# A change to a kernel

A Trainium2 kernel in Tile. Each change is traced through the code before it is run; then its result is given, and at the end why.

## The inputs

From the reference program:

~~~python
D_MODEL = 1024
BATCH = 1
SEQ = 256
DEPTH = 1
N_Q_HEADS = 8
N_KV_HEADS = 2
HEAD_DIM = 64
WINDOW = 128
ATTN_BLOCK = WINDOW
ROPE_THETA = 10000.0
MLSTM_HEADS = 4
MLSTM_HEAD_DIM = 128
MLSTM_CHUNK = 64
CONV_WIDTH = 4
D_FF = -(-8 * D_MODEL // (3 * 256)) * 256
NORM_EPS = 1e-6
ATTN_Q_WIDTH = N_Q_HEADS * HEAD_DIM
ATTN_KV_WIDTH = N_KV_HEADS * HEAD_DIM
MLSTM_WIDTH = MLSTM_HEADS * MLSTM_HEAD_DIM
IN_SPLIT_SIZES = (ATTN_Q_WIDTH, ATTN_KV_WIDTH, ATTN_KV_WIDTH,
                  MLSTM_WIDTH, MLSTM_WIDTH, MLSTM_WIDTH, MLSTM_WIDTH,
                  MLSTM_HEADS, MLSTM_HEADS, D_MODEL, D_MODEL)
IN_WIDTH = sum(IN_SPLIT_SIZES)
MIX_A = D_MODEL // 2
MIX_B = D_MODEL - MIX_A
CHUNK = 128
A_GROUPS = 4
A_GROUP_DIM = MIX_A // A_GROUPS
B_HEAD_DIM = 64
B_HEADS = MIX_B // B_HEAD_DIM
LORA_W = 64
LORA_A = 64
LORA_G = 160
RWKV_COLS = 3 * MIX_B + LORA_W + LORA_A + LORA_G
IN_COLS = 2 * MIX_A + RWKV_COLS
ALPHA = (2 * DEPTH) ** 0.25
BETA = (8 * DEPTH) ** -0.25
def setup_inputs(seed=0):
    out = dict(first_inputs(seed))
    for name, value in second_inputs(seed + 1).items():
        if name != "x":
            out[name + "_2"] = value
    return out
def setup_inputs(seed=0):
    import zlib
    import numpy as np
    out = dict(_drawn_inputs(seed))
    spreads = {}
    factors = {'conv_b': 8.0,
     'attn_sinks': 8.0,
     'mlstm_norm_w': 3.187,
     'g_post_ffn': 2.826,
     'emb_ln_b_2': 2.793,
     'b_ada_2': 4.908,
     'sg_ln_g_2': 29.749,
     'sg_ln_b_2': 64.0,
     'b_s_2': 6.971,
     'w_up_2': 8.0,
     'a0_2': 8.0,
     'a_up_2': 2.899,
     'k_k_2': 23.105,
     'k_a_2': 7.474,
     'r_k_2': 2.978,
     'lnx_g_2': 27.967,
     'lnx_b_2': 64.0,
     'ln1_b_2': 2.819,
     'ln2_b_2': 2.906}
    for name, (base, spread) in spreads.items():
        noise = np.random.default_rng([zlib.crc32(name.encode()), seed]).standard_normal(out[name].shape)
        drawn = base * np.exp(spread * noise) if base else spread * noise
        out[name] = __import__('jax').numpy.asarray(drawn.astype(out[name].dtype))
    for name, factor in factors.items():
        out[name] = (out[name] * factor).astype(out[name].dtype)
    return out
~~~

## The kernel

This version passes the check below. Parts that the changes do not touch are left out, as marked.

~~~python
import math
from contextlib import ExitStack
import numpy as np
import concourse.bass as bass
import concourse.tile as tile
from concourse import mybir
F32 = mybir.dt.float32
F32R = mybir.dt.float32r
BF16 = mybir.dt.bfloat16
I32 = mybir.dt.int32
AF = mybir.ActivationFunctionType
ALU = mybir.AluOpType
AX = mybir.AxisListType
PSUM = bass.MemoryType.PSUM
DRAM = bass.MemoryType.DRAM
P = 128
D = 1024
T = 256
NB = 2
KT = D // P
# ... lines 21 to 29 left out
    plan = None
    def __init__(self, pool, **bufs):
        self.pool, self.bufs = pool, bufs
    def tile(self, shape, dt, name, tag=None):
        tag = tag or name
        t = self.pool.tile(shape, dt, tag=tag, name=name, bufs=self.bufs.get(tag, 1))
        if self.plan:
            self.plan.tile((id(self), tag), self.bufs.get(tag, 1), t.tensor.name)
        return t
GO = 0.0
# ... lines 40 to 51 left out
class Plan:
# ... lines 53 to 58 left out
        self.at, self.threads, self.thread, self.table, self.prefix = {}, [], None, None, {}
        self.busy, self.window, self.columns, self.cold, self.boost, self.level = [], 0, 0.0, False, None, None
    def add(self, rank, gen, need=None):
        self.threads.append(Thread(rank, gen, self.now, need))
# ... lines 63 to 74 left out
    def step(self, th, boost=False):
# ... lines 76 to 116 left out
    def choose(self, e):
        go = [(x, self.ready(x)) for x in self.wait[e] if not x.deps]
        go = [(x.rank, x.seq, t, x) for x, t in go if t <= self.now + (0.1 if e == "scalar" else 0.0)]
        if go:
            _, _, t, x = min(go, key=lambda g: g[:2])
# ... lines 122 to 131 left out
        return sum(n for _, n in self.busy)
    def tile(self, tag, n, name):
        if tag[1] in FREED:
            self.places.setdefault(tag, [0.0] * n)
            self.fresh[name] = tag, None, None
            return
        r = self.rings.setdefault(tag, [])
        self.fresh[name] = None, r[-n:] if tag[1] == "row" else r[-n:][:len(r) >= n], r[-1:]
        r.append(name)
    def drop(self, *tiles):
        for t in tiles:
            self.dead.add(t.tensor.name)
            self.release(t.tensor.name)
# ... lines 145 to 148 left out
    def rect(a):
        if a.space == DRAM:
            return a.tensor.name, 0, math.inf, 0, math.inf
        step, n = a.ap[0]
        lo, p = a.offset % step, a.offset // step
        return a.tensor.name, p, p + n, lo, lo + 1 + sum(max(0, s) * (n - 1) for s, n in list(a.ap)[1:])
    def issue(self, engine, op, args, kw, call):
# ... lines 156 to 160 left out
        x.engine, x.op, x.aps, x.kw, x.args = engine, op, aps, kw, args
# ... lines 162 to 173 left out
        before = set()
# ... lines 175 to 191 left out
        before = {y for y in before if y is not x and y.end is None}
# ... lines 193 to 199 left out
        self.wait[engine].append(x)
# ... lines 201 to 208 left out
        for _, tag in x.new:
# ... lines 210 to 227 left out
        aps, kw, op, engine = x.aps, x.kw, x.op, x.engine
# ... lines 229 to 242 left out
                    w = 4 * n * (0.3 if m <= 32 else 0.55 if kw.get("tile_position") else 1.0)
                    n = max(2.4 * m if kw.get("tile_position") else 4 * m, w)
# ... lines 245 to 309 left out
        self.plan, self.name, self.engine = plan, name, engine
# ... lines 311 to 320 left out
class Builder:
    def __init__(self, tc, io, out):
        self.tc, self.nc, self.io, self.out = tc, tc.nc, io, out
        self.plan = None
# ... lines 325 to 348 left out
        with self.tc.high_priority(offset=1):
# ... lines 350 to 360 left out
    def pssm(self, name="sm"):
        return self.ps.tile([P, 512], F32, tag="sm", name=name)
# ... lines 363 to 387 left out
    def sm(self, shape, name, dt=F32):
# ... lines 389 to 429 left out
    def vrows(self):
        return self.scr.tile([P, D], F32, tag="s4", name="vrows")[:, 0:P]
# ... lines 432 to 469 left out
    def ada_row(self, w, cv, idx, b_ada, row, g_row=None, how="pe"):
# ... lines 471 to 473 left out
            gr = self.rows.tile([P, D], F32, tag="row", name="grow")
# ... lines 475 to 491 left out
        return self.rows.tile([P, D], F32, tag="row", name=name)
    def brow(self, ap, w=D):
        row = self.rows.tile([P, D], F32, tag="row", name="brow")
        self.nc.gpsimd.dma_start(row[:, 0:w], ap.partition_broadcast(P))
        return row
    def setup(self):
# ... lines 498 to 504 left out
        nc.gpsimd.affine_select(out=self.ident, in_=self.ident, compare_op=ALU.is_equal, fill=0.0, base=0,
                                pattern=[[-1, P]], channel_multiplier=1)
# ... lines 507 to 561 left out
    def affine(self, g, b, sc, sh, name):
# ... lines 563 to 569 left out
        B = self.const.tile([P, KT], F32, name=name + "B")
        nc.vector.tensor_tensor(B, t, sh, op=ALU.add)
        return A, B
    def xn_tile(self):
        return self.scr.tile([P, D], F32, tag="s4", name="xn")
# ... lines 575 to 579 left out
    def main(self):
# ... lines 581 to 583 left out
        with tc.tile_pool(name="start", bufs=1) as pool:
# ... lines 585 to 661 left out
        self.plan.level = 5
# ... lines 663 to 682 left out
        self.plan.level = None
# ... lines 684 to 691 left out
    def stream(self, jobs):
        jobs = iter(jobs)
        queue, nxt = [], [next(jobs, None)]
        def fill():
            while nxt[0] and len(queue) < 2:
                _, _, _, ev, last = nxt[0]
# ... lines 698 to 721 left out
        self.plan.level = level
# ... lines 723 to 728 left out
        self.plan.level = None
# ... lines 730 to 733 left out
    def pair_jobs(self, ev, ws, xT, post, level=None):
        bank = []
# ... lines 736 to 830 left out
    def alpha_residual(self, ev, b, grow, each):
        nc = self.nc
        yield "gate." + ev
        for h in range(2):
# ... lines 835 to 837 left out
            t = self.scr.tile([P, 512], F32, tag="res", name="res")
# ... lines 839 to 842 left out
    def to_hT(self, xn, A, B, hT, b, ev):
        nc = self.nc
        hf = self.scr.tile([P, D], F32, tag="s4", name="hf")
        pss = []
        for q in range(2):
            x = xn(q)
            ps = self.pssm()
            for j in range(4):
                nc.tensor.transpose(ps[:, j * P:(j + 1) * P], x[:, j * P:(j + 1) * P], self.ident)
            pss.append(ps)
        yield GO
        for q, ps in enumerate(pss):
            for j in range(4):
                k = q * 4 + j
                o, i = hf[:, k * P:(k + 1) * P], ps[:, j * P:(j + 1) * P]
                if q == 0:
                    nc.vector.tensor_scalar(o, i, A[:, k:k + 1], B[:, k:k + 1], op0=ALU.mult, op1=ALU.add)
                else:
                    nc.scalar.activation(o, i, AF.Identity, scale=A[:, k:k + 1], bias=B[:, k:k + 1])
# ... lines 862 to 864 left out
            nc.scalar.copy(hi, h3)
# ... lines 866 to 868 left out
    def ln_apply(self, st, src):
# ... lines 870 to 875 left out
        def half(h):
# ... lines 877 to 879 left out
        return half
    def row_affine(self, gb, ev):
        for b in range(NB):
            for h in range(2):
                s = slice(h * 512, (h + 1) * 512)
                for i, op in enumerate((ALU.mult, ALU.add)):
# ... lines 886 to 888 left out
    def chain_rms(self, ev, b, hT, nxt):
# ... lines 890 to 894 left out
        xn = self.scr.tile([P, D], F32, tag="s4", name="xn")
        def half(h):
            s = slice(h * 512, (h + 1) * 512)
            nc.vector.tensor_scalar(xn[:, s], self.x[:, b, s], r, None, op0=ALU.mult)
            return xn[:, s]
        yield from self.to_hT(half, *self.aff[nxt], hT(), b, nxt)
        self.plan.drop(xn)
    def chain_ln(self, ev, b, residual, hT, nxt, gb):
# ... lines 903 to 905 left out
        half = self.ln_apply(st, x)
        if hT is None:
            yield
            for h in range(2):
                s = slice(h * 512, (h + 1) * 512)
                v = half(h)
                for i, op in enumerate((ALU.mult, ALU.add)):
# ... lines 913 to 918 left out
        yield from self.to_hT(half, *self.aff[nxt], hT(), b, nxt)
        if b == NB - 1:
            self.plan.add(5, self.row_affine(gb, nxt + ".x"), {"m2": "r1"}.get(nxt))
    def ada(self, jobs, pe=False):
# ... lines 923 to 925 left out
        def fetch(i):
            w, cv, c0, _ = slots[i][0]
# ... lines 928 to 935 left out
            raws.append(rv)
        for i in range(min(2, len(slots))):
            fetch(i)
        for i, ((w, cv, c0, finish), s) in enumerate(slots):
            raw = raws[i]
            if pe:
                if s == 0:
                    ps = self.ps.tile([P, 512], F32, tag="ad", name="ad")
                for q in range(4):
                    g, o = 32 * q, s // 2 * T
                    nc.tensor.matmul(ps[g:g + 32, o:o + T], lhsT=cv["rep"][:, s % 2 * 4 + q, :], rhs=raw[:, q, :],
                                     start=s % 2 == 0, stop=s % 2 == 1, tile_position=(0, g))
                yield GO
            else:
                if s == 0:
                    part = self.scr.tile([P, 512], F32, tag="part", name="part")
# ... lines 952 to 961 left out
            if s == 3:
                if pe:
                    part = self.scr.tile([P, 512], F32, tag="part", name="part")
                    nc.scalar.copy(part, ps)
# ... lines 966 to 968 left out
    def ada_vec(self, w, cv, idx, bias, col):
# ... lines 970 to 975 left out
        return [(w, cv, idx * D + h * 512, lambda part, one, h=h: finish(h, part, one)) for h in range(2)]
    def ada_gate(self, w, cv, idx, b_ada, ev, g_row=None):
        nc = self.nc
        row = self.new_row(ev)
        nc.gpsimd.dma_start(row, b_ada[0, idx * D:(idx + 1) * D].partition_broadcast(P))
# ... lines 981 to 983 left out
        def finish(h, part, one):
            pr = self.ps.tile([P, 512], F32, tag="ad", name="adr")
            nc.tensor.matmul(pr, lhsT=one, rhs=part, start=True, stop=True)
            s = slice(h * 512, (h + 1) * 512)
# ... lines 988 to 993 left out
        return [(w, cv, idx * D + h * 512, lambda part, one, h=h: finish(h, part, one)) for h in range(2)]
# ... lines 995 to 1006 left out
    def ffn_jobs(self, ev, wg, g0, wu, u0, hT, lag):
# ... lines 1008 to 1019 left out
        def tok(b, acc):
            def steps():
                h2 = act(*acc)
                yield
                ps = self.pssm()
# ... lines 1025 to 1036 left out
        for f in range(4, FT, 2):
            ws = [(w, c + (f + i) * P) for w, c in ((wg, g0), (wu, u0)) for i in range(2)]
            jobs += self.pair_jobs(ev, ws, hT, lambda pg, pu, f=f: feat(f, pg, pu))
# ... lines 1040 to 1060 left out
    def planned(self, mT, close):
# ... lines 1062 to 1083 left out
        with tc.tile_pool(name="ffn1", bufs=1) as pool:
# ... lines 1085 to 1096 left out
        with tc.tile_pool(name="mix2", bufs=1) as pool:
# ... lines 1098 to 1105 left out
        with tc.tile_pool(name="ffn2", bufs=1) as pool:
# ... lines 1107 to 1112 left out
    def rope_tables(self):
        nc, io = self.nc, self.io
        c = self.const
        posi = self.scr.tile([2, P], I32, tag="s4", name="posi")
        nc.gpsimd.dma_start(posi, io["positions"][0].rearrange("(a b) -> a b", b=P))
        posf = self.scr.tile([2, P], F32, tag="s4", name="posf")
        nc.vector.tensor_copy(posf, posi)
        ps = self.pssm()
# ... lines 1121 to 1126 left out
        ang = self.scr.tile([P, D], F32, tag="s4", name="ang")
        k = self.scr.tile([P, D], F32, tag="s4", name="angk")
        W = NB * 32
# ... lines 1130 to 1148 left out
    def rope(self, out, src, tab, b, nh, perm):
        nc = self.nc
        s = src.rearrange("p (h d) -> p h d", d=64)
        cos = tab[:, 1, b, :].unsqueeze(1).broadcast_to([P, nh, 32])
        sin = tab[:, 0, b, :].unsqueeze(1).broadcast_to([P, nh, 32])
        rt = self.scr.tile([P, 4, 8, 32], F32, tag="s4", name="rt")
# ... lines 1155 to 1168 left out
    def attention(self, qps, kvps):
# ... lines 1170 to 1173 left out
        for b in range(NB):
            qr = ph.tile([P, 512], F32, tag="t2", name="qr")
            kr = ph.tile([P, P], F32, tag="kr", name="kr")
            qkv = self.scr.tile([P, D], F32, tag="s4", name="qkv")
            nc.scalar.copy(qkv[:, 0:512], qps[b])
            nc.scalar.copy(qkv[:, 512:512 + P], kvps[b][:, 0:P])
            nc.scalar.copy(va[:, b, :], kvps[b][:, P:2 * P])
            self.rope(qr, qkv[:, 0:512], self.scq, b, 8, True)
            self.rope(kr, qkv[:, 512:512 + P], self.sc, b, 2, False)
            pq = self.pssm()
            for j in range(4):
                nc.tensor.transpose(pq[:, j * P:(j + 1) * P], qr[:, j * P:(j + 1) * P], self.ident)
            nc.scalar.copy(qT[:, :, b * P:(b + 1) * P], pq.rearrange("p (j t) -> p j t", j=4))
            pk = self.pssm()
            nc.tensor.transpose(pk[:, 0:P], kr, self.ident)
            nc.scalar.copy(kT[:, b * P:(b + 1) * P], pk[:, 0:P])
        yT = [ph.tile([P, 4, T], F32R, name="yaT" + s) for s in ("_hi", "_lo")]
        for b in range(NB):
# ... lines 1192 to 1196 left out
            tq = slice(b * P, (b + 1) * P)
            for i in range(4 // hp):
                pg = [self.pssm() for _ in range(2)]
                for u in range(hp):
                    for g in range(2):
                        r = slice(64 * g, 64 * g + 64)
                        nc.tensor.matmul(pg[g][:, u * nk:(u + 1) * nk], lhsT=qT[r, i * hp + u, tq], rhs=kT[r, 0:nk],
                                         start=True, stop=True)
                for g in range(2):
                    nc.vector.tensor_tensor(s[:, g * 4 + i * hp:g * 4 + (i + 1) * hp, :],
                                            pg[g].rearrange("p (h k) -> p h k", h=hp),
                                            am.unsqueeze(1).broadcast_to([P, hp, nk]), op=ALU.add)
            mx = self.sm([P, 8], "att_mx")
            nc.vector.tensor_reduce(mx, s, AX.X, ALU.max)
# ... lines 1211 to 1227 left out
            po = self.pssm()
            for kt in range(b + 1):
                pT = self.scr.tile([P, 2, 512], F32, tag="s4", name="pT")
                for g in range(2):
                    pt = self.pssm()
                    for j in range(4):
                        nc.tensor.transpose(pt[:, j * P:(j + 1) * P], s[:, g * 4 + j, kt * P:(kt + 1) * P], self.ident)
                    nc.scalar.copy(pT[:, g, :], pt)
                for g in range(2):
                    nc.tensor.matmul(po[64 * g:64 * g + 64, :], lhsT=va[:, kt, 64 * g:64 * g + 64], rhs=pT[:, g, :],
                                     start=kt == 0, stop=kt == b, tile_position=(0, 64 * g))
            p3 = po.rearrange("p (j t) -> p j t", j=4)
            hi, lo = (y[:, :, b * P:(b + 1) * P] for y in yT)
            nc.scalar.copy(hi, p3)
            nc.vector.tensor_tensor(lo, p3, hi.bitcast(F32), op=ALU.subtract)
# ... lines 1243 to 1257 left out
    def mlstm_gates(self, ps):
        nc, ph = self.nc, self.ph
        space = [self.rows.tile([P, 4, T], F32, tag="row", name="grows") for _ in range(2)]
        place = {}
        def row(n, p=4, w=T):
# ... lines 1263 to 1275 left out
        ones, zero = (t[0:4].broadcast_to([4, P]) for t in (self.one, self.zero))
        b, c, M = row("b"), row("c"), row("M")
        h = [slice(0, P), slice(P, T)]
# ... lines 1279 to 1282 left out
        nc.vector.tensor_tensor_scan(M[:, h[0]], zero, c[:, h[0]], 0.0, op0=ALU.add, op1=ALU.max)
        nc.vector.tensor_tensor(m0, M[:, P - 1:P], b[:, P - 1:P], op=ALU.add)
        nc.vector.tensor_tensor_scan(M[:, h[1]], zero, c[:, h[1]], m0, op0=ALU.add, op1=ALU.max)
# ... lines 1286 to 1292 left out
        pc = self.pssm()
        for i, src in enumerate((c[:, h[0]], cx, c[:, h[1]], em[:, h[0]], em[:, h[1]])):
# ... lines 1295 to 1297 left out
        bounce = self.dram.tile([1, 4 * T], F32, name="bounce")
        nc.gpsimd.dma_start(bounce[0].rearrange("(h t) -> h t", h=4), nM)
        dm = self.scr.tile([P, 4, T], F32, tag="s4", name="dm")
# ... lines 1301 to 1304 left out
        nc.vector.tensor_tensor(d4, d4, self.tmask.unsqueeze(1).broadcast_to([P, 8, P]), op=ALU.add)
        return (dm[:, :, 0:P], om, dm[:, :, P:T]), cols
    def mlstm(self, qk, vx, nM, cols, so):
# ... lines 1308 to 1310 left out
        for h in range(4):
# ... lines 1312 to 1315 left out
            pS = self.pssm()
# ... lines 1317 to 1320 left out
            sws.append(sw)
        yT = [ph.tile([P, 4, T], F32R, name="ymT" + s) for s in ("_hi", "_lo")]
        for b in range(NB):
            pn = [self.pssm(), self.pssm()]
# ... lines 1325 to 1359 left out
            pt = self.pssm()
# ... lines 1361 to 1369 left out
    def mixer1_consts(self):
# ... lines 1371 to 1373 left out
        nc.gpsimd.affine_select(out=self.amask[:, 0:P], in_=self.amask[:, 0:P], compare_op=ALU.is_gt, fill=NEG,
                                base=0, pattern=[[1, P]], channel_multiplier=-1)
        nc.gpsimd.affine_select(out=self.amask[:, P:T], in_=self.amask[:, P:T], compare_op=ALU.is_ge, fill=NEG,
                                base=0, pattern=[[-1, P]], channel_multiplier=1)
        self.tmask = c.tile([P, P], F32, name="tmask")
        nc.gpsimd.memset(self.tmask, 0.0)
        nc.gpsimd.affine_select(out=self.tmask, in_=self.tmask, compare_op=ALU.is_ge, fill=NEG,
                                base=0, pattern=[[1, P]], channel_multiplier=-1)
# ... lines 1382 to 1387 left out
        self.one = c.tile([64, 1], F32, name="one")
        nc.vector.memset(self.one, 1.0)
        self.zero = c.tile([64, 1], F32, name="zero")
        nc.vector.memset(self.zero, 0.0)
        self.nwh = c.tile([P, 4], F32, name="nwh")
        nc.vector.tensor_scalar(self.nwh, self.c1["nw"], 0.5, None, op0=ALU.mult)
    def mixer1(self, hT, first):
# ... lines 1395 to 1419 left out
        for b in range(NB):
            nc.scalar.copy(vx[:, b, :, 0:P], pv[b].rearrange("p (h d) -> p h d", h=4))
        po = self.tokmajor(w, 2304, hT)
        so = self.rows.tile([P, NB, 512], F32, tag="row", name="so")
# ... lines 1424 to 1431 left out
        for q in range(4):
# ... lines 1433 to 1442 left out
            for i in range(2):
                f = q * 2 + i
                ps = self.psmm()
                for u, (s, y) in enumerate(((sa, yaT), (sb, ymT))):
# ... lines 1447 to 1458 left out
    def mixer2_consts(self):
        nc, io, c = self.nc, self.io, self.const
        mk = lambda n, w: c.tile([P, w], F32, name=n)
        r1 = self.new_row("lora1")
        self.wl, self.gl = r1[:, 0:512], r1[:, 512:D]
# ... lines 1464 to 1466 left out
        ws = self.scr.tile([P, D], F32, tag="s4", name="w_s")[:, 0:512].rearrange("p (g s) -> p g s", g=4)
        nc.gpsimd.dma_start(ws, io["w_s_2"][0].rearrange("g t s -> t g s"))
        omu = mk("omu", 15)
        nc.vector.tensor_scalar(omu[:, 0:14], self.c2["mu"], -1.0, 1.0, op0=ALU.mult, op1=ALU.add)
        nc.vector.tensor_scalar(omu[:, 14:15], self.c2["mu2"], -1.0, 1.0, op0=ALU.mult, op1=ALU.add)
        mu = mk("mu", 15)
        nc.vector.tensor_copy(mu[:, 0:14], self.c2["mu"])
        nc.vector.tensor_copy(mu[:, 14:15], self.c2["mu2"])
        self.mu, self.omu = mu, omu
        hv = mk("halves", 12)
        nc.vector.tensor_scalar(hv[:, 0:4], self.c2["w0"], 0.5, None, op0=ALU.mult)
        nc.vector.tensor_scalar(hv[:, 4:8], self.c2["a0"], 0.5, None, op0=ALU.mult)
        nc.vector.tensor_scalar(hv[:, 8:12], self.c2["k_a"], 0.5, None, op0=ALU.mult)
        self.w0h, self.a0h, self.kah = hv[:, 0:4], hv[:, 4:8], hv[:, 8:12]
        self.oka = mk("oka", 4)
        nc.vector.tensor_scalar(self.oka, self.kah, -1.0, 1.0, op0=ALU.mult, op1=ALU.add)
        yield
        self.bones = mk("bones", P)
        nc.vector.memset(self.bones, 0.0)
        nc.vector.memset(self.bones[0:64, 0:64], 1.0)
        nc.vector.memset(self.bones[64:128, 64:128], 1.0)
        nc.gpsimd.affine_select(out=ws, in_=ws, compare_op=ALU.is_ge, fill=0.0, base=0,
                                pattern=[[0, 4], [-1, P]], channel_multiplier=1)
        sel2 = lambda out, op, base0, pat, cm: [nc.gpsimd.affine_select(
            out=out[h * 64:(h + 1) * 64], in_=out[h * 64:(h + 1) * 64], compare_op=op, fill=0.0, base=base0,
            pattern=pat, channel_multiplier=cm) for h in range(2)]
        self.gmask = c.tile([P, 2, 64], F32, name="gmask")
        nc.gpsimd.memset(self.gmask, 1.0)
        for i in range(2):
            sel2(self.gmask[:, i, :], ALU.is_ge, i - 1, [[1, 64]], -1)
# ... lines 1497 to 1523 stand in the diff
        nc.vector.memset(self.kdec, -0.5 * math.exp(-0.5))
    def shift(self, out, ps, i, n=P):
        nc = self.nc
        self.plan.level = 2
        nc.scalar.activation(out, ps, AF.Identity, scale=self.omu[0:n, i:i + 1])
        nc.vector.scalar_tensor_tensor(out[:, 1:T], ps[:, 0:T - 1], self.mu[0:n, i:i + 1], out[:, 1:T],
                                       op0=ALU.mult, op1=ALU.add)
        self.plan.level = None
    def ht(self, name, shape=(2, T), dt=F32):
        return self.ph.tile([P] + list(shape), dt, tag="h", name=name)
    def it(self, name, shape=(2, T)):
        return self.ph.tile([P] + list(shape), F32, tag="h", name=name)
    def lowrank_jobs(self, w, hT, lr):
        nc = self.nc
        def first(sl):
            ps = self.psmm()
            yield from self.feat(ps, 0, sl, hT)
            h1 = self.ht("lr1")
            xw, tw = h1[:, 0, :], h1[0:64, 1, :]
            self.shift(xw, ps[:, 0:T], 12)
            nc.scalar.activation(tw, xw[0:64], AF.Tanh)
            lr.extend((xw, tw))
            self.plan.drop(ps)
        def gate(i, n, sl):
            ps = self.psmm()
            yield from self.feat(ps, 0, sl, hT, n)
            if n == P:
                lr.append(self.ht("lr2"))
# ... lines 1552 to 1560 left out
    def rkv_jobs(self, w, u, hT, e, names):
        jobs = []
        for n in names:
            base, mi = {"r": (1024, 0), "k": (1536, 4), "v": (2048, 8)}[n]
# ... lines 1565 to 1570 left out
            jobs += self.pair_jobs(None, [(w, base + (2 * u + i) * P) for i in range(2)], hT, post)
        return jobs
    def rwkv_pre(self, e, u, lr):
# ... lines 1574 to 1579 left out
        pw, pa = self.pssm(), self.pssm()
        cols = lambda i, f: (slice(f * P, (f + 1) * P), slice(i * T, (i + 1) * T))
        for i, f in enumerate(F):
            fs, o = cols(i, f)
            nc.tensor.matmul(pw[:, o], lhsT=self.wl[0:64, fs], rhs=tw, start=True, stop=True)
            nc.tensor.matmul(pa[:, o], lhsT=self.wl[64:128, fs], rhs=xw[64:128], start=True, stop=True)
        for i, f in enumerate(F):
            fs, o = cols(i, f)
            nc.scalar.activation(th_w[:, i, :], pw[:, o], AF.Tanh, scale=0.5, bias=self.w0h[:, f:f + 1])
            nc.scalar.activation(al[:, i, :], pa[:, o], AF.Tanh, scale=0.5, bias=self.a0h[:, f:f + 1])
        self.plan.drop(pw, pa)
        yield GO
        pg = self.pssm()
        for i, f in enumerate(F):
# ... lines 1594 to 1596 left out
        nc.scalar.copy(gT.rearrange("p f t -> p (f t)"), pg)
        self.plan.drop(pg)
        lr.append(u)
# ... lines 1600 to 1602 left out
        yield GO
# ... lines 1604 to 1612 left out
        nc.vector.tensor_tensor(cum, cum, mid.unsqueeze(2).broadcast_to([P, 8, 64]), op=ALU.subtract)
# ... lines 1614 to 1626 left out
        for i, f in enumerate(F):
# ... lines 1628 to 1630 left out
        for i, f in enumerate(F):
# ... lines 1632 to 1635 left out
        for i, f in enumerate(F):
# ... lines 1637 to 1643 left out
        for i, f in enumerate(F):
# ... lines 1645 to 1647 left out
        ar, bk = ([self.ht(n, d) for i in range(2)] for n, d in (("ar", (2, 4, 64)), ("bk", (4, 2, 64))))
        for i in range(2):
            nc.vector.scalar_tensor_tensor(ar[i][:, 0], PP[:, 4 * i:4 * i + 4, 0:64], -1.0, c4(kk, i),
                                           op0=ALU.mult, op1=ALU.mult)
            nc.vector.tensor_tensor(ar[i][:, 1], PP[:, 4 * i:4 * i + 4, 1:65], c4(rT, i), op=ALU.mult)
# ... lines 1653 to 1655 left out
        for i in range(2):
            for j, t in enumerate((kf, kk)):
                nc.vector.tensor_tensor(bk[i][:, :, j, :], c4(t, i), cum[:, 4 * i:4 * i + 4, :], op=ALU.mult)
        self.plan.drop(rT, al, cum, PP, kk, kf)
        e.update(u=u, gT=gT, ss=ss, ar=ar, bk=bk, D=Dc)
    def head_rsqrt(self, sq, op, add, scale=None):
        nc = self.nc
        pc = self.pssm()
# ... lines 1664 to 1676 left out
        nc.scalar.copy(rx, r.unsqueeze(2).broadcast_to([P, 8, 64]))
        yield GO
        pn = self.pssm()
# ... lines 1680 to 1685 left out
    def rwkv_tok(self, e):
# ... lines 1687 to 1689 left out
        pb = self.pssm()
        for i in range(2):
            nc.tensor.matmul(pb[:, i * T:(i + 1) * T], lhsT=self.bones, rhs=e["ss"][:, i, :], start=True, stop=True)
        e["bv"] = self.ht("bv")
        nc.vector.tensor_tensor(flat(e["bv"]), pb, flat(e["v"]), op=ALU.mult)
        self.plan.drop(e["ss"], pb)
        yield GO
        RB, W = e["RB"], [self.ht("W", (4, P)) for _ in range(4)]
        ZA = [self.ht("ZA", (4, P)) for _ in range(2)]
        e.update(W=W, ZA=ZA)
        pt = self.pssm()
        for i in range(2):
            for b in range(NB):
                o = (2 * i + b) * P
                nc.tensor.transpose(pt[:, o:o + P], e["ar"][i][:, 0, 2 * b:2 * b + 2, :], self.ident)
        for i in range(2):
            nc.scalar.copy(ZA[i][:, :, 64:P], pt[:, i * T:(i + 1) * T].rearrange("p (g d) -> p g d", d=64))
        self.plan.drop(pt)
        yield GO
        for i in range(2):
            pt = self.pssm()
            for c in range(4):
                nc.tensor.transpose(pt[0:64, c * P:(c + 1) * P], e["v"][:, i, c * 64:(c + 1) * 64], self.ident)
            for q in range(2):
                nc.scalar.copy(W[2 * i + q][0:64, :, 0:64].rearrange("p (b h) d -> p b h d", b=2),
                               pt[0:64].rearrange("p (b q h d) -> p q b h d", b=2, q=2, h=2)[:, q])
            self.plan.drop(pt)
            yield GO
        for i in range(2):
            pt = self.pssm()
            for c in range(4):
                nc.tensor.transpose(pt[:, c * P:(c + 1) * P], e["bk"][i][:, c], self.ident)
            nc.scalar.copy(RB[:, 8 * i:8 * i + 8, 1, :], pt.rearrange("p (g d) -> p g d", d=64))
            self.plan.drop(pt)
            yield GO
        self.plan.drop(e["v"], *e["bk"])
    def rwkv_gram(self, e):
        nc, ph = self.nc, self.ph
# ... lines 1728 to 1734 stand in the diff
            for c in range(4):
                for h in range(2):
                    r = slice(64 * h, 64 * h + 64)
                    nc.tensor.matmul(pvs[h][:, c], lhsT=bk[i][r, c], rhs=ar[i][r, :, c, :], start=True, stop=True,
                                     tile_position=(64 * h, 0))
            yield GO
            for h, (pg, pv) in enumerate(zip(pgs, pvs)):
                for m, dst in enumerate((GA[i].rearrange("p (b h c) t -> p h b c t", b=2, h=2)[:, h],
                                         RB[:, 8 * i:8 * i + 8, 0, :].rearrange("p (b c h) t -> p h b c t", b=2, h=2)[:, h])):
                    nc.vector.tensor_tensor(dst, pv[:, :, m, :].rearrange("p (b c) t -> p b c t", b=2),
                                            self.gmask[:, m].unsqueeze(1).unsqueeze(1).broadcast_to([P, 2, 2, 64]),
# ... lines 1746 to 1788 stand in the diff
        nc = self.nc
        mm = nc.tensor.matmul
        GA, W, ZA = (e[n] for n in ("GA", "W", "ZA"))
        pz = self.pssm()
        z3 = pz.rearrange("p (s t) -> p s t", t=64)
        for s in range(8):
            for c in range(2):
                mm(z3[64 * c:64 * c + 64, s, :], lhsT=GA[s // 4][0:64, 2 * (s % 4) + c, :],
                   rhs=W[s // 4 * 2 + c][0:64, s % 4, 0:64], start=True, stop=True, tile_position=(0, 64 * c))
        for i in range(2):
            nc.vector.tensor_copy(ZA[i][:, :, 0:64], z3[:, 4 * i:4 * i + 4, :])
        self.plan.drop(pz, *GA)
        self.plan.set("z%d" % e["u"])
        yield
# ... lines 1803 to 1812 stand in the diff
                for k in range(2):
                    for j, (l, r) in enumerate(pairs):
                        c = (k + j) % 2
                        q = slice(64 * c, 64 * c + 64)
# ... lines 1817 to 1831 stand in the diff
            p3 = ps.rearrange("p (h t) -> p h t", t=64)
            for h in range(8):
                for c in range(2):
                    if step == 0:
                        mm(p3[hi[c], h, 0:32], lhsT=LT[lo[c], h, 32:64], rhs=Xf[lo[c], h, 0:32], start=True, stop=True,
                           tile_position=(64 * c, 64 * c + 32))
                    else:
                        mm(p3[lo[c], h, 32:64], lhsT=Pm[hi[c], h, 0:32], rhs=XT[hi[c], h, 32:64], start=True, stop=True,
                           tile_position=(64 * c + 32, 64 * c))
            for c in range(2):
                if step == 0:
                    nc.scalar.copy(Pm[hi[c], :, 0:32], p3[hi[c], :, 0:32])
                else:
                    nc.scalar.copy(XT[lo[c], :, 32:64], p3[lo[c], :, 32:64])
            self.plan.drop(ps)
            yield
        self.plan.drop(Pm, Xf, LT)
    def rwkv_state(self, e):
        nc = self.nc
        mm = nc.tensor.matmul
        yield "z%d" % e["u"]
        RB, W, XT, ZA, ar = (e[n] for n in ("RB", "W", "XT", "ZA", "ar"))
        half = [slice(0, 64), slice(64, 128)]
        for i in range(2):
            pvs = [self.pssm() for _ in half]
            v3 = [pv.rearrange("p (g t) -> p g t", t=P) for pv in pvs]
            for g in range(4):
                for k, q in enumerate(half):
                    mm(v3[k][64:P, g, :], lhsT=XT[q, 4 * i + g, :], rhs=ZA[i][q, g, :], start=True, stop=True,
                       tile_position=(64 * k, 64))
            nc.scalar.copy(W[2 * i][64:P], v3[0][64:P])
            nc.vector.tensor_copy(W[2 * i + 1][64:P], v3[1][64:P])
            self.plan.drop(*pvs)
            yield GO
        self.plan.drop(XT, *ZA)
        F, M, G = self.it("F", (2, 3, 64)), self.it("M", (2, 2, 64)), self.it("G", (3, 2, 64))
        D = e["D"].rearrange("p (i c) -> p i c", i=2)
        w = lambda i, c, h: W[2 * i + c % 2][:, 2 * (c // 2) + h, :]
        rb = lambda i, c, h: RB[:, 8 * i + 2 * c + h]
        pu = self.pssm()
        u4 = pu[:, 0:384].rearrange("p (c i t) -> p c i t", c=3, i=2)
        first = True
        for c in range(3):
            for i in range(2):
                for h in range(2):
                    mm(u4[half[h], c, i, :], lhsT=rb(i, c, h)[:, 1, :], rhs=w(i, c, h)[:, 0:64], start=first,
                       stop=c == 0, tile_position=(0, 64 * h), skip_group_check=True)
                first = False
        yield GO
        nc.vector.tensor_tensor(G[:, 0], u4[:, 0], D[:, :, 0].unsqueeze(2).broadcast_to([P, 2, 64]), op=ALU.mult)
        for i in range(2):
            pf = self.pssm()
            f4 = pf[:, 0:384].rearrange("p (c m t) -> p c m t", c=3, m=2)
            for c in range(1, 4):
                for h in range(2):
                    n = 2 if c < 3 else 1
                    mm(f4[half[h], c - 1, 0:n, :], lhsT=w(i, c, h)[64:P, 64:P], rhs=rb(i, c, h)[64:P, 0:n, :],
                       start=True, stop=True, tile_position=(64, 64 * h))
            nc.vector.tensor_tensor(M[:, i], f4[:, 0:2, 1, :], self.id64.unsqueeze(1).broadcast_to([P, 2, 64]), op=ALU.add)
            nc.vector.tensor_tensor(F[:, i], f4[:, :, 0, :], ar[i][:, 1, 1:4, :], op=ALU.add)
            self.plan.drop(pf)
            yield GO
        self.plan.drop(*ar)
        py = self.pssm()
        y4 = py.rearrange("p (i c t) -> p i c t", i=2, c=4)
        first = True
        for c in range(4):
            for i in range(2):
                for h in range(2):
                    mm(y4[half[h], i, c, :], lhsT=w(i, c, h)[:, 0:64], rhs=rb(i, c, h)[:, 0, :], start=first,
                       stop=c == 0, tile_position=(0, 64 * h), skip_group_check=True)
                first = False
        yield GO
        for c in range(1, 4):
            if c < 3:
                for i in range(2):
                    for h in range(2):
                        r = half[h]
                        mm(u4[r, c, i, :], lhsT=M[r, i, c - 1, :], rhs=G[r, c - 1, i, :], start=False, stop=True,
                           tile_position=(64 * h, 64 * h), skip_group_check=True)
                nc.vector.tensor_tensor(G[:, c], u4[:, c], D[:, :, c].unsqueeze(2).broadcast_to([P, 2, 64]), op=ALU.mult)
            for i in range(2):
                for h in range(2):
                    r = half[h]
                    mm(y4[r, i, c, :], lhsT=G[r, c - 1, i, :], rhs=F[r, i, c - 1, :], start=False, stop=True,
                       tile_position=(64 * h, 64 * h), skip_group_check=True)
            yield GO
        e["y"] = y = self.it("y")
        nc.scalar.copy(y.rearrange("p i t -> p (i t)"), py)
        self.plan.drop(M, F, G, RB, pu, py, *W)
        yield
    def rwkv_out(self, e, mT):
# ... lines 1924 to 1926 left out
        pm = self.pssm()
# ... lines 1928 to 1931 left out
        sq = self.it("ysq")
# ... lines 1933 to 1939 left out
        for i in range(2):
# ... lines 1941 to 1945 left out
            nc.scalar.copy(mT[0][:, 4 + f, :], y[:, i, :])
# ... lines 1947 to 1949 left out
    def gelu2(self, src, out, t=None):
        nc = self.nc
        if t is None:
            t = self.scr.tile([P, 512], F32, tag="res", name="gl_t")
# ... lines 1954 to 1960 left out
    def gmlp(self, g, mT):
        nc, io = self.nc, self.io
        row = self.new_row("sgrow")
        gr, br = row[:, 0:512], row[:, 512:D]
# ... lines 1965 to 1982 left out
        for q in range(2):
            yield "pu%d" % q
            u2 = self.scr.tile([P, 512], F32, tag="res", name="gl_t")
# ... lines 1986 to 1992 left out
            sg = self.scr.tile([P, 512], F32, tag="res", name="sg")
            nc.vector.tensor_tensor(sg.rearrange("p (f b t) -> p f b t", f=2, b=NB), ps.rearrange("p (f b t) -> p f b t", f=2, b=NB),
                                    self.bs[:, 2 * q:2 * q + 2, :].unsqueeze(2).broadcast_to([P, 2, NB, P]), op=ALU.add)
# ... lines 1996 to 2004 left out
    def mixer2_jobs(self, ev, hT):
        w = self.io["w_in_2"][0]
        g, es, lr = self.m2 = {}, [{}, {}], []
        def value(b, acc):
            if b == 0:
                g["vv"] = self.scr.tile([P, NB, 512], F32, tag="s4", name="vv")
            self.nc.scalar.copy(g["vv"][:, b, :], acc[0])
# ... lines 2012 to 2028 left out
    def lora2(self):
# ... lines 2030 to 2032 left out
        self.bs = r2[:, 512:D].rearrange("p (g t) -> p g t", g=4)
        self.nc.gpsimd.dma_start(r2[:, 512:D], io["b_s_2"][0].rearrange("g t -> (g t)").partition_broadcast(P))
# ... lines 2035 to 2037 left out
    def mixer2(self):
# ... lines 2039 to 2051 left out
        for u, e in enumerate(es):
# ... lines 2053 to 2059 left out
def build(tc, io, out):
    with ExitStack() as ctx:
# ... lines 2062 to 2066 left out
        k.scr = pool("scr", s4=4, part=1, res=2, junk=1)
# ... lines 2068 to 2070 left out
        k.dram = Pool(ctx.enter_context(tc.tile_pool(name="dram", bufs=1, space=DRAM)))
# ... lines 2072 to 2124 left out
def kernel(**inputs):
# ... lines 2126 to 2129 left out
    for name in _INS:
        a = np.ascontiguousarray(inputs[name])
        arrays[f"in_{name}_dram"] = a
        io[name] = nc.dram_tensor(f"in_{name}_dram", a.shape, mybir.dt.from_np(a.dtype), kind="ExternalInput").ap()
    out = nc.dram_tensor("out_0_dram", (1, T, D), F32, kind="ExternalOutput").ap()
# ... lines 2135 to 2138 left out
~~~

## The check

Each version is built for the chip and then run in the instruction-level simulator with its race detector on. The run must end, and the outputs must be finite and agree with the reference within bounds. A version can fail by a data race, a semaphore race, a deadlock, NaN or inf, wrong values, a read of memory that it has not written, or a refusal by the build. The simulator fills memory that was never written with NaN and refuses most reads of bytes that still belong to an earlier tile. Tile gives a tile its slot at its first write; tiles of one tag take their slots in the order in which the code first writes them, while other ready work may be reordered; a deadlock over slots is found when the kernel is built. The race detector takes semaphore waits and drains, with what follows from them, as order. Queue order serves between TensorE's matmuls and transposes, except in the row-tile case below; on another engine it does not order a compute instruction's write after an earlier compute instruction's read, whatever the distance. It also counts as data races, when nothing orders them, two engines on one PSUM bank and 32-partition quadrant, reads included; two matmuls from different row tiles of one tiling mode into one bank and quadrant; and two Pool instructions in which different Q7 cores both read or both write the same 16 partitions, the cores being counted from each operand's start partition. A wait on an engine's compute instruction covers its earlier compute instructions. Most reads of SBUF or PSUM bytes last written under another tensor's name are refused, padding included.

## Change 1, to the kernel above

~~~diff
--- before.py
+++ after.py
@@ -1497,27 +1497,40 @@
         self.id64 = c.tile([P, 64], F32, name="id64")
         nc.gpsimd.memset(self.id64, 1.0)
         sel2(self.id64, ALU.is_equal, 0, [[-1, 64]], 1)
-        self.half = c.tile([P, 64], F32, name="half")
-        nc.gpsimd.memset(self.half, 0.0)
-        m3 = self.half.rearrange("p (j r) -> p j r", r=32)
-        nc.gpsimd.memset(m3[:, :, 16:32], 1.0)
-        sel2(m3, ALU.is_ge, 0, [[-32, 2], [0, 32]], 1)
-        sel2(m3, ALU.is_ge, 15, [[32, 2], [0, 32]], -1)
-        zero = self.scr.tile([P, D], F32, tag="s4", name="zero")
-        nc.gpsimd.memset(zero[:, 0:520], 0.0)
-        self.images = []
-        for u in range(2):
-            ims = [self.dram.tile([P, 520], F32, name="image%d%d" % (u, i)) for i in range(3)]
-            for im in ims[0:2]:
-                nc.gpsimd.dma_start(im, zero[:, 0:520])
-            self.images.append(ims)
+        self.halves = []
+        for n in (8, 16):
+            half = c.tile([P, 64], F32, name="half%d" % n)
+            nc.gpsimd.memset(half, 0.0)
+            m3 = half.rearrange("p (j r) -> p j r", r=2 * n)
+            nc.gpsimd.memset(m3[:, :, n:2 * n], 1.0)
+            sel2(m3, ALU.is_ge, 0, [[-2 * n, 32 // n], [0, 2 * n]], 1)
+            sel2(m3, ALU.is_ge, n - 1, [[2 * n, 32 // n], [0, 2 * n]], -1)
+            self.halves.append(half)
+        yield
+        self.tri8 = mk("tri8", 64)
+        nc.gpsimd.memset(self.tri8, 1.0)
+        t3 = self.tri8.rearrange("p (j r) -> p j r", r=8)
+        sel2(t3, ALU.is_ge, 0, [[-8, 8], [0, 8]], 1)
+        sel2(t3, ALU.is_ge, -1, [[8, 8], [1, 8]], -1)
+        self.blk8 = mk("blk8", 8)
+        nc.gpsimd.memset(self.blk8, 1.0)
+        sel2(self.blk8, ALU.is_ge, 0, [[-8, 8]], 1)
+        sel2(self.blk8, ALU.is_ge, 7, [[8, 8]], -1)
+        self.pos8 = mk("pos8", 8)
+        nc.vector.tensor_reduce(self.pos8, self.id64.rearrange("p (b i) -> p i b", i=8), AX.X, ALU.add)
+        self.bones8 = mk("bones8", P)
+        nc.gpsimd.memset(self.bones8, 1.0)
+        b3 = self.bones8.rearrange("p (j r) -> p j r", r=8)
+        for base, step, cm in ((0, -8, 1), (7, 8, -1)):
+            nc.gpsimd.affine_select(out=b3, in_=b3, compare_op=ALU.is_ge, fill=0.0, base=base,
+                                    pattern=[[step, 16], [0, 8]], channel_multiplier=cm)
         yield
         pw = self.pssm()
         for g in range(4):
             nc.tensor.transpose(pw[:, g * P:(g + 1) * P], ws[:, g, :], self.ident)
         self.wsT = c.tile([P, 4, P], F32, name="wsT")
         nc.scalar.copy(self.wsT.rearrange("p g t -> p (g t)"), pw)
-        self.plan.drop(zero, ws, pw)
+        self.plan.drop(ws, pw)
         two = mk("two", 2)
         self.fhalf, self.kdec = two[:, 0:1], two[:, 1:2]
         nc.vector.memset(self.fhalf, 0.5)
@@ -1728,7 +1741,18 @@
         ar, bk = e["ar"], e["bk"]
         e["RB"] = RB = self.act.tile([P, 16, 2, 64], F32, tag="hT", name="RB")
         e["GA"] = GA = [self.ht("GA", (8, 64)) for _ in range(2)]
-        e["im"] = self.images[e["u"]]
+        pl = self.pssm()
+        p3 = pl.rearrange("p (g t) -> p g t", t=64)
+        for i in range(2):
+            for b in range(2):
+                for q in range(2):
+                    for h in range(2):
+                        c = 2 * b + (q + h) % 2
+                        r, o = slice(64 * h, 64 * h + 64), 64 * (c % 2)
+                        nc.tensor.matmul(p3[o:o + 64, 4 * i + 2 * b + h, :], lhsT=bk[i][r, c, 1, :], rhs=ar[i][r, 0, c, :],
+                                         start=True, stop=True, tile_position=(64 * h, o))
+        self.plan.add(2 + 0.5 * e["u"], self.rwkv_base(e, pl))
+        yield GO
         for i in range(2):
             pgs = [self.pssm() for _ in range(2)]
             pvs = [pg.rearrange("p (c m t) -> p c m t", c=4, m=2) for pg in pgs]
@@ -1746,43 +1770,49 @@
                                             op=ALU.mult)
                 self.plan.drop(pg)
                 yield GO
-            im = e["im"][2]
-            nc.sync.dma_start(bass.AP(im.tensor, im.offset + 8 * i * 4160, [[64, 64], [4160, 8], [1, 64]]),
-                                GA[i][64:P])
         self.plan.set("gram%d" % e["u"])
-        e["L"], e["X"], e["XT"] = self.it("L", (8, 64)), self.it("X", (8, 64)), self.it("XT", (8, 64))
-        self.plan.add(1, self.rwkv_base(e))
         yield GO
-    def diag(self, img):
-        return bass.AP(img.tensor, img.offset, [[1040, 64], [64, 16], [1, 16]])
-    def image(self, img, c):
-        return bass.AP(img.tensor, img.offset + c * 4160, [[64, 64], [8320, 8], [1, 64]])
-    def from_image(self, eng, t, img):
-        for c in range(2):
-            eng.dma_start(t[64 * c:64 * c + 64], self.image(img, c))
-    def rwkv_base(self, e):
-        nc = self.nc
-        quad = self.scr.tile([P, 4, 256], F32, tag="s4", name="base")
-        Z, X, XbT = (quad[0:64, i, :].rearrange("p (i j) -> p i j", i=16) for i in range(3))
-        nc.gpsimd.memset(quad[0:64, 1, :], 0.0)
-        nc.gpsimd.memset(quad[0:64, 1, 0:256:17], 1.0)
-        nc.sync.dma_start(Z, self.diag(e["im"][2]))
-        self.from_image(nc.sync, e["L"], e["im"][2])
+    def rwkv_base(self, e, pl):
+        nc = self.nc
+        e["L"], e["X"], e["XT"] = L, X, XT = self.it("L", (8, 64)), self.it("X", (8, 64)), self.it("XT", (8, 64))
+        w = self.scr.tile([P, D], F32, tag="s4", name="base")
+        Ld, E = (w[:, 0:512].rearrange("p (h t) -> p h t", h=8) for _ in range(2))
+        cmp, Xc, t3 = (w[:, 512 + 64 * i:576 + 64 * i].rearrange("p (h i) -> p h i", h=8) for i in range(3))
+        p3 = pl.rearrange("p (h t) -> p h t", h=8)
+        over = lambda t: t.unsqueeze(1).broadcast_to([P, 8, t.shape[-1]])
+        nc.vector.tensor_tensor(Ld, p3, over(self.tri8), op=ALU.mult)
+        nc.scalar.copy(L, p3)
+        self.plan.drop(pl)
+        nc.vector.tensor_reduce(cmp, Ld.rearrange("p h (b i) -> p h i b", i=8), AX.X, ALU.add)
+        nc.vector.tensor_tensor(cmp, cmp, over(self.pos8), op=ALU.add)
+        nc.vector.tensor_tensor(w[:, 0:512].rearrange("p (m j) -> p m j", j=8),
+                                w[:, 512:576].unsqueeze(2).broadcast_to([P, 64, 8]),
+                                self.pos8.unsqueeze(1).broadcast_to([P, 64, 8]), op=ALU.mult)
+        pb = self.pssm()
+        nc.tensor.matmul(pb, lhsT=self.bones8, rhs=w[:, 0:512], start=True, stop=True)
+        nc.scalar.copy(w[:, 0:512], pb)
+        self.plan.drop(pb)
+        nc.vector.tensor_copy(Xc, over(self.pos8))
+        e["Ls"] = [self.it("Lh", (8, 64)) for _ in range(2)]
+        for t, half in zip(e["Ls"], self.halves):
+            nc.vector.tensor_tensor(t, L, over(half), op=ALU.mult)
+        B = w[:, 0:512].rearrange("p (h i j) -> p h i j", i=8, j=8)
+        for i in range(1, 8):
+            nc.vector.tensor_tensor(t3[:, :, 0:i + 1], B[:, :, i, 0:i + 1], Xc[:, :, 0:i + 1], op=ALU.mult)
+            nc.vector.tensor_reduce(Xc[:, :, i], t3[:, :, 0:i + 1], AX.X, ALU.add)
+        nc.vector.tensor_tensor(XT.rearrange("p h (b i) -> p h b i", i=8), Xc.unsqueeze(2).broadcast_to([P, 8, 8, 8]),
+                                self.blk8.unsqueeze(1).unsqueeze(3).broadcast_to([P, 8, 8, 8]), op=ALU.mult)
+        self.plan.drop(w)
         yield
-        for i in range(1, 16):
-            t3 = quad[0:64, 3, 0:i * i].rearrange("p (c j) -> p c j", c=i)
-            nc.vector.tensor_tensor(t3, X[:, 0:i, 0:i].rearrange("p j c -> p c j"),
-                                    Z[:, 0:i, i].unsqueeze(1).broadcast_to([64, i, i]), op=ALU.mult)
-            nc.vector.tensor_reduce(X[:, i, 0:i], t3, AX.X, ALU.add)
-            if i in (8, 12):
-                yield
-        nc.sync.dma_start(self.diag(e["im"][0]), X)
-        nc.vector.tensor_copy(XbT, X.rearrange("p i j -> p j i"))
-        nc.sync.dma_start(self.diag(e["im"][1]), XbT)
-        self.plan.drop(quad)
-        yield
-        for n, im, eng in zip(("X", "XT"), e["im"], (nc.sync, nc.sync)):
-            self.from_image(eng, e[n], im)
+        px = self.pssm()
+        x3 = px.rearrange("p (h t) -> p h t", h=8)
+        for h in range(8):
+            for c in range(2):
+                q = slice(64 * c, 64 * c + 64)
+                nc.tensor.matmul(x3[q, h, :], lhsT=XT[q, h, :], rhs=self.id64[q], start=True, stop=True,
+                                 tile_position=(64 * c, 64 * c))
+        nc.scalar.copy(X, x3)
+        self.plan.drop(px)
         yield
         self.plan.set("base%d" % e["u"])
     def rwkv_z(self, e):
@@ -1803,10 +1833,9 @@
     def rwkv_levels(self, e):
         nc = self.nc
         mm = nc.tensor.matmul
-        LT, Xf, XT = e["L"], e["X"], e["XT"]
         yield "base%d" % e["u"]
-        L, Pm = self.it("Lh", (8, 64)), self.it("Pm", (8, 64))
-        nc.vector.tensor_tensor(L, LT, self.half.unsqueeze(1).broadcast_to([P, 8, 64]), op=ALU.mult)
+        LT, Xf, XT, Ls = (e[n] for n in ("L", "X", "XT", "Ls"))
+        Pm = self.it("Pm", (8, 64))
         def prods(*pairs):
             pss = [self.pssm().rearrange("p (h t) -> p h t", t=64) for _ in pairs]
             for h in range(8):
@@ -1817,15 +1846,16 @@
                         mm(pss[j][q, h, :], lhsT=l[q, h, :], rhs=r[q, h, :], start=True, stop=True,
                            tile_position=(64 * c, 64 * c))
             return pss
-        d, = prods((L, Xf))
-        nc.scalar.copy(Pm, d)
-        self.plan.drop(d)
-        yield
-        dX, dT = prods((XT, Pm), (Pm, XT))
-        nc.vector.tensor_tensor(Xf, Xf, dX, op=ALU.add)
-        nc.vector.tensor_tensor(XT, XT, dT, op=ALU.add)
-        self.plan.drop(L, dX, dT)
-        yield
+        for L in Ls:
+            d, = prods((L, Xf))
+            nc.scalar.copy(Pm, d)
+            self.plan.drop(d)
+            yield
+            dX, dT = prods((XT, Pm), (Pm, XT))
+            nc.vector.tensor_tensor(Xf, Xf, dX, op=ALU.add)
+            nc.vector.tensor_tensor(XT, XT, dT, op=ALU.add)
+            self.plan.drop(L, dX, dT)
+            yield
         lo, hi = ([slice(64 * c + o, 64 * c + o + 32) for c in range(2)] for o in (0, 32))
         for step in range(2):
             ps = self.pssm()
~~~

### Trace

1. The hunks in order.
- Hunk 1, `mixer2_consts`: `half`, `zero` (tag `s4`) and the DRAM `images` go. New const tiles are `half8`, `half16`, `tri8`, `blk8`, `pos8` and `bones8`, built by Pool memsets and selects and one DVE reduce. One more `yield`.
- Hunk 2, `rwkv_gram`: a new PSUM tile `pl` (tag `sm`, [128,512] fp32, one bank) is filled by 16 matmuls at `tile_position=(64 * h, o)`. `rwkv_base(e, pl)` starts earlier.
- Hunk 3: the image DMAs go. `rwkv_base` is rewritten on `w` (tag `s4`), PSUM tiles `pb` and `px`, and tag `h` tiles `L`, `X`, `XT` and two `Lh`.
- Hunk 4, `rwkv_levels`: takes `Ls` from `e` after `yield "base%d"`.
- Hunk 5: the level step loops over the two `Ls`.

2. Masks of hunk 1. The selects keep an element where base + cm·p + pattern ≥ 0, with p local to the 64-partition half in those made by `sel2`.
- `half8`: `r=16`, pattern `[[-16, 4], [0, 16]]`, 4×16 = 64 elements. It keeps p ≥ 16j and p ≤ 16j+7, with columns 8..15 of each block set to one. `half16` has the constants of the old `half`.
- `tri8`: p ≥ 8j and 8j+r−1−p ≥ 0, the strict upper triangle of each 8-block.
- `blk8[p,j]` is one for p//8 = j. `pos8[p,i]` sums `id64` over b, so it is one for p%8 = i.
- `bones8`: 16×8 = 128 columns, block diagonal over all 128 partitions.
Each tile is memset or reduced in full before any select or read. All Pool operands are in SBUF, so they are legal. Tile generates the waits between the Pool instructions.

3. Removed blocks. The memset of `zero`, four zeroing DMAs, the `GA[i][64:P]` stores and the image loads go, with their DMA waits. No printed line still reads `self.images`, `self.half` or `e["im"]`. `drop(ws, pw)` matches the removal of `zero`.

4. The `pl` matmuls by hand, with `c = 2 * b + (q + h) % 2`, `o = 64 * (c % 2)` and slot g = 4i+2b+h.
- i=0, b=0, q=0, h=0: c=0, rows 0..63, output partitions 0..63, g=0, tile (0,0).
- q=0, h=1: c=1, rows 64..127, output 64..127, g=1, tile (64,64).
- q=1, h=0: c=1, rows 0..63, output 64..127, g=0, tile (0,64).
- q=1, h=1: c=0, rows 64..127, output 0..63, g=1, tile (64,0).
- b=1, q=0, h=0: c=2, rows 0..63, output 0..63, g=2, tile (0,0).
- Last: i=1, b=1, q=1, h=1: c=2, rows 64..127, output 0..63, g=7, tile (64,0).
Every (g, half) pair is written once, 16 writes of [64,64], so `pl` is covered. `bk[i][r, c, 1, :]` and `ar[i][r, 0, c, :]` are [64,64], written in `rwkv_pre`. The tile positions equal the start partitions of operands and output. Each matmul has `start=True, stop=True` and nothing accumulates, so clearing the written-bits harms no data.

5. Do two row tiles write one bank and quadrant? All 16 matmuls are 64×64 tiles, one tiling mode, and all write the single bank of `pl`. Matmul 2 (row tile 64) and matmul 3 (row tile 0) both write partitions 64..127, quadrants 2 and 3, at columns 64..127 and 0..63. Matmuls 1 and 4 do the same on quadrants 0 and 1, as do 4 and 5. The order of `(q + h) % 2` separates the quadrants only within one q.

6. What orders matmul 2 against matmul 3? They sit back to back on the TensorE queue, with no `yield`, drain or other engine's read between them. Their bytes are disjoint, so no data dependency joins them, and their inputs are all written before the loop. Tile gives two TensorE writes into one bank queue order only. The check states that queue order does not serve across row tiles. The Trainium skill, "PSUM — Partial Sum Buffer", says that different row tiles must not access one bank at the same time, that software has to synchronise them, and that a different address in the same bank and quadrant still collides. The surrounding code avoids this pattern: the Gram loop just below uses `pgs = [self.pssm() for _ in range(2)]`, one bank per h, and `rwkv_state` uses `pvs = [self.pssm() for _ in half]`. In `prods`, row tile c writes only half c of a given tile. The lines of `Plan.issue` are mostly left out, and none of its printed lines adds a wait here. The pair is unordered on every schedule: a data race.

7. Could a later reuse of an input insert a wait inside the loop? A wait on DVE for `bk[1]` or `ar[1]` could fall at i=1, but that waits on VectorE, not on the earlier matmuls. Within i=0 the pairs 2/3 and 1/4 remain exposed.

8. Readers of `pl`. `nc.vector.tensor_tensor(Ld, p3, over(self.tri8))` and `nc.scalar.copy(L, p3)` are two engines on one bank. Tile serialises any same-bank pair of two engines within a tensor, so these two are ordered. The DVE instruction has one PSUM input, which is legal.

9. The layout of `w`. `Ld` takes columns 0..511, `cmp` 512..575, `Xc` 576..639 and `t3` 640..703, inside 1024. `cmp` is written by the reduce before `w[:, 512:576]` is read. The spread overwrites `Ld` after the reduce has read it, a dependency on one tile that Tile tracks. `pb` is a full 128×128 by 512 matmul into its own bank, copied back by ScalarE.

10. The recurrence. `Xc` starts as `pos8`. At i=1, `t3[:, :, 0:2]` is written and reduced into `Xc[:, :, 1]`. At i=7 the slice is 0:8. Entry i of `B` is one through the added `pos8`, so the old `Xc[i]` carries the identity term. `t3` is read only where it was just written. `XT` is written in full as [128,8,8,8].

11. `px`. Row tile c writes partitions 64c..64c+63 at tile (64c,64c), so the two row tiles keep to separate quadrants. `id64[q]` starts on the same partition as `XT[q]`. All 512 columns are written before `nc.scalar.copy(X, x3)`.

12. Levels and slots. `e["L"]`, `e["X"]`, `e["XT"]` and `e["Ls"]` are set before `base%d`, and read after the yield. Each `L` is dropped once, and `LT` stays for the last level. Tag `h` now holds `L` and two `Lh` earlier than before, and `pl` adds one live `sm` tile. The buffer counts of `h` and `sm` are left out, so a slot shortage cannot be shown. The const growth is about 1.1 KiB per partition.

13. Weighing. The operands are legal, the reads are of written bytes, and the arithmetic looks consistent. A build-time slot deadlock is possible but rests on lines left out. The certain fault is in hunk 2: row tiles 0 and 64 write the same quadrants of the bank of `pl` with only queue order between them. The race detector is expected to report it at the first `rwkv_gram`, on the third matmul.

Verdict before the run: it fails with a data race (chance of passing: 12 in 100).

### Result

The version failed with a data race.

~~~text
PsumBankConflict: PSUM bank conflict (core 0): PE WRITE(sm_5417) and the earlier PE WRITE(sm_5417) both use PSUM bank 2, partitions 64-95, and nothing orders them: the earlier instruction is PE instruction #3004 and engine PE is only synchronized with PE instructions through #2987. PSUM collision: two Tensor Engine matmuls from different row tiles (stationary operands at SBUF partitions 64 and 0, tiling mode 64x64) write the same PSUM bank quadrant (partitions 64-127 and 64-127) without ordering. The PE array runs different row tiles of one tiling mode concurrently; on trn2 this is NRT error 1004 (PSUM_COLLISION) at 4 or more fp32 columns per matmul and silently wrong sums at 1-2 columns.
Prior Instruction I-5452 :  PE Matmult out=[dt.float32@sm_5417_set+32832:[[512, 64], [1, 64]]] in=[dt.float32@ar_5352_set+32832:[[512, 64], [1, 64]], dt.float32@bk_5354_set+32960:[[512, 64], [1, 64]]] start_tensor_calc=True stop_tensor_calc=True tile_size=(64, 64) tile_position=(64, 64) 
Current Instruction I-5454 :  PE Matmult out=[dt.float32@sm_5417_set+32768:[[512, 64], [1, 64]]] in=[dt.float32@ar_5352_set+64:[[512, 64], [1, 64]], dt.float32@bk_5354_set+192:[[512, 64], [1, 64]]] start_tensor_calc=True stop_tensor_calc=True tile_size=(64, 64) tile_position=(0, 64) 
~~~

## Trying a fix

Steps 5 and 6 found it: I-5452 at (64, 64) and I-5454 at (0, 64) are matmuls 2 and 3 into `pl`, sm_5417, both on partitions 64-127. The repair gives each h, hence each row tile, its own bank, and gathers both into `L`.

~~~diff
--- before.py
+++ after.py
@@ -1742,6 +1742,6 @@
         e["RB"] = RB = self.act.tile([P, 16, 2, 64], F32, tag="hT", name="RB")
         e["GA"] = GA = [self.ht("GA", (8, 64)) for _ in range(2)]
-        pl = self.pssm()
-        p3 = pl.rearrange("p (g t) -> p g t", t=64)
+        pl = [self.pssm() for _ in range(2)]
+        p3 = [t.rearrange("p (g t) -> p g t", t=64) for t in pl]
         for i in range(2):
             for b in range(2):
@@ -1750,5 +1750,5 @@
                         c = 2 * b + (q + h) % 2
                         r, o = slice(64 * h, 64 * h + 64), 64 * (c % 2)
-                        nc.tensor.matmul(p3[o:o + 64, 4 * i + 2 * b + h, :], lhsT=bk[i][r, c, 1, :], rhs=ar[i][r, 0, c, :],
+                        nc.tensor.matmul(p3[h][o:o + 64, 2 * i + b, :], lhsT=bk[i][r, c, 1, :], rhs=ar[i][r, 0, c, :],
                                          start=True, stop=True, tile_position=(64 * h, o))
         self.plan.add(2 + 0.5 * e["u"], self.rwkv_base(e, pl))
@@ -1779,9 +1779,10 @@
         Ld, E = (w[:, 0:512].rearrange("p (h t) -> p h t", h=8) for _ in range(2))
         cmp, Xc, t3 = (w[:, 512 + 64 * i:576 + 64 * i].rearrange("p (h i) -> p h i", h=8) for i in range(3))
-        p3 = pl.rearrange("p (h t) -> p h t", h=8)
         over = lambda t: t.unsqueeze(1).broadcast_to([P, 8, t.shape[-1]])
-        nc.vector.tensor_tensor(Ld, p3, over(self.tri8), op=ALU.mult)
-        nc.scalar.copy(L, p3)
-        self.plan.drop(pl)
+        for h in range(2):
+            nc.scalar.copy(L.rearrange("p (m h) t -> p h m t", h=2)[:, h],
+                           pl[h][:, 0:256].rearrange("p (m t) -> p m t", t=64))
+        self.plan.drop(*pl)
+        nc.vector.tensor_tensor(Ld, L, over(self.tri8), op=ALU.mult)
         nc.vector.tensor_reduce(cmp, Ld.rearrange("p h (b i) -> p h i b", i=8), AX.X, ALU.add)
         nc.vector.tensor_tensor(cmp, cmp, over(self.pos8), op=ALU.add)
~~~

Each bank now receives eight matmuls from a single row tile, filling 256 columns on all 128 partitions. The two copies restore slot 4i+2b+h in `L`, and `Ld` is then made from SBUF. The new cost is one more live `sm` bank. The counts of `sm` and `h` are left out, so a slot deadlock remains the main risk, as does a fault that the race hid. The recurrence and the remaining tile positions recount as consistent. Chance of passing: 77 in 100.

The patched version passed the check.

The run confirms that one bank per row tile removes the race and that the build finds slots for both `pl` tiles; the patched version was not run on a chip. It cures the fault, since no two row tiles share a bank of `pl`. It gives up one more live `sm` bank, and `Ld` now waits for both ScalarE copies of `L` instead of reading PSUM. The printed lines show no other place to mend.

## Why change 1 failed

Disjoint columns do not help: the Trainium skill, "PSUM — Partial Sum Buffer", forbids two row tiles of one tiling mode in one bank and quadrant without synchronisation, and from 4 fp32 columns upward this raises error 1004. Each matmul here writes 64 columns, so a chip would be harmed too (not run). Before the change these products came from the Gram loop, which `pgs` protects with one bank per h.

The trace in hindsight. Steps 4 to 6 decided it, and they hold: they named the second and third matmuls and their tiles.

Step 6 rested partly on the left-out lines of `Plan.issue`; the message shows that nothing ordered the pair. Step 12 left a slot shortage open because the counts of `h` and `sm` are left out; the patched version builds with two live `pl` tiles. The code behind steps 10 and 11 is unchanged there, and the pass supports those steps in the simulator only. Steps 8 and 9 differ there in two points: `L` is filled by two ScalarE copies, one per bank, and `Ld` is made from `L` in SBUF, so VectorE no longer reads `pl`. No second fault showed.

To carry over. When a change adds tiled matmuls whose row position and output partitions vary separately, list (row tile, bank, quadrant) for every matmul of the loop, across trips as well as within one. Two row tiles of one tiling mode on one bank and quadrant need separate PSUM tiles, outputs in different quadrants, or a wait or an explicit drain between them, even with disjoint columns.
